# A change to a kernel

A Trainium2 kernel in raw Bass. Each change is traced through the code before it is run; then its result is given, and at the end why.

## The inputs

From the reference program:

~~~python
D_MODEL = 1024
BATCH = 1
SEQ = 256
DEPTH = 2
N_MIXERS = 2
N_ATTN_LAYERS = (DEPTH + 1) // 2
N_GDN_LAYERS = DEPTH // 2
D_FF = 2816
NORM_EPS = 1e-6
ATTN_Q_HEADS = 16
ATTN_KV_HEADS = 4
ATTN_HEAD_DIM = 64
ATTN_GROUP = ATTN_Q_HEADS // ATTN_KV_HEADS
WINDOW = 128
ATTN_BLOCK = 128
ROPE_DIM = ATTN_HEAD_DIM // 4
ROPE_THETA = 500000.0
ATTN_Q_W = ATTN_Q_HEADS * ATTN_HEAD_DIM
ATTN_KV_W = ATTN_KV_HEADS * ATTN_HEAD_DIM
ATTN_IN = ATTN_Q_W + 2 * ATTN_KV_W
GDN_HEADS = 8
GDN_DK = 128
GDN_DV = 128
GDN_CONV = 4
GDN_CHUNK = 64
GDN_QK_W = GDN_HEADS * GDN_DK
GDN_V_W = GDN_HEADS * GDN_DV
GDN_CONV_W = 2 * GDN_QK_W + GDN_V_W
GDN_IN = GDN_CONV_W + GDN_V_W + 2 * GDN_HEADS
kernel_name = "hybrid_swa_sink_gdn_macaron"
_drawn_inputs = setup_inputs
def setup_inputs(seed: int = 0) -> dict:
    key = jax.random.key(seed)
    ks = jax.random.split(key, 24)
    f32 = jnp.float32
    def nrm(k, shape, fan_in):
        return jax.random.normal(k, shape, f32) * (fan_in ** -0.5)
    def gain(k, shape):
        return 1.0 + 0.05 * jax.random.normal(k, shape, f32)
    x = jax.random.normal(ks[0], (BATCH, SEQ, D_MODEL), f32)
    positions = (jnp.arange(SEQ, dtype=jnp.int32)[None, :]
                 + jax.random.randint(ks[1], (BATCH, 1), 0, 4096, dtype=jnp.int32))
    dt = jnp.exp(jax.random.uniform(ks[17], (N_GDN_LAYERS, GDN_HEADS), f32, np.log(1e-3), np.log(1e-1)))
    return {
        "x": x,
        "positions": positions,
        "ffn1_norm": gain(ks[2], (DEPTH, D_MODEL)),
        "ffn1_w_gate_up": nrm(ks[3], (DEPTH, D_MODEL, 2 * D_FF), D_MODEL),
        "ffn1_w_down": nrm(ks[4], (DEPTH, D_FF, D_MODEL), D_FF),
        "mix_norm": gain(ks[5], (DEPTH, D_MODEL)),
        "ffn2_norm": gain(ks[6], (DEPTH, D_MODEL)),
        "ffn2_w_gate_up": nrm(ks[7], (DEPTH, D_MODEL, 2 * D_FF), D_MODEL),
        "ffn2_w_down": nrm(ks[8], (DEPTH, D_FF, D_MODEL), D_FF),
        "attn_w_in": nrm(ks[9], (N_ATTN_LAYERS, D_MODEL, ATTN_IN), D_MODEL),
        "attn_b_in": 0.02 * jax.random.normal(ks[10], (N_ATTN_LAYERS, ATTN_IN), f32),
        "attn_sinks": jax.random.normal(ks[11], (N_ATTN_LAYERS, ATTN_Q_HEADS), f32),
        "attn_w_out": nrm(ks[12], (N_ATTN_LAYERS, ATTN_Q_W, D_MODEL), ATTN_Q_W),
        "attn_b_out": 0.02 * jax.random.normal(ks[13], (N_ATTN_LAYERS, D_MODEL), f32),
        "gdn_w_in": nrm(ks[14], (N_GDN_LAYERS, D_MODEL, GDN_IN), D_MODEL),
        "gdn_conv_w": nrm(ks[15], (N_GDN_LAYERS, GDN_CONV, GDN_CONV_W), GDN_CONV),
        "gdn_A_log": jnp.log(jax.random.uniform(ks[16], (N_GDN_LAYERS, GDN_HEADS), f32, 1.0, 16.0)),
        "gdn_dt_bias": dt + jnp.log(-jnp.expm1(-dt)),
        "gdn_norm_w": gain(ks[18], (N_GDN_LAYERS, GDN_DV)),
        "gdn_w_out": nrm(ks[19], (N_GDN_LAYERS, GDN_V_W, D_MODEL), GDN_V_W),
        "final_norm": gain(ks[20], (D_MODEL,)),
    }
def setup_inputs(seed=0):
    import zlib
    import numpy as np
    out = dict(_drawn_inputs(seed))
    spreads = {}
    factors = {'gdn_norm_w': 2.681}
    for name, (base, spread) in spreads.items():
        noise = np.random.default_rng([zlib.crc32(name.encode()), seed]).standard_normal(out[name].shape)
        drawn = base * np.exp(spread * noise) if base else spread * noise
        out[name] = __import__('jax').numpy.asarray(drawn.astype(out[name].dtype))
    for name, factor in factors.items():
        out[name] = (out[name] * factor).astype(out[name].dtype)
    return out
~~~

## The kernel

This version passes the check below. Parts that the changes do not touch are left out, as marked.

~~~python
from contextlib import ExitStack
import numpy as np
import concourse.bass as bass
from concourse import mybir
ALU = mybir.AluOpType
ACT = mybir.ActivationFunctionType
F32 = mybir.dt.float32
F32R = mybir.dt.float32r
BF16 = mybir.dt.bfloat16
I32 = mybir.dt.int32
AX = mybir.AxisListType.X
P = 128
D = 1024
SEQ = 256
TT = SEQ // P
KT = D // P
DFF = 2816
FC = 256
NCH = DFF // FC
EPS = 1e-6
BANK = 512
# ... lines 22 to 27 stand in the diff
THETA = 500000.0
MASKED = -1e30
# ... lines 30 to 32 left out
CONV = 4
# ... lines 34 to 55 left out
NORM_ROWS, CONV_ROWS = 2 * 3 * KT, CONV * 3 * D // P
def norm_col(e, kt):
    return (e % 3) * 2 * KT + (e // 3) * KT + kt
def quarters(e):
    if e == 6:
        return [(t, half) for t in range(TT) for half in range(2)]
    return [(t, half) for half in range(2) for t in range(TT)]
# ... lines 63 to 112 left out
def build(nc, x, positions, ffn1_norm, ffn1_w_gate_up, ffn1_w_down, mix_norm, ffn2_norm,
# ... lines 114 to 117 left out
    with ctx:
        def sb(name, shape, dt=F32, where=ctx):
            return where.enter_context(nc.sbuf_tensor(name, shape, dt))
        def sem(name):
            return ctx.enter_context(nc.semaphore(name))
# ... lines 123 to 125 left out
        xT_hi, xT_lo = xT[:, :, 0, :], xT[:, :, 1, :]
        w_raw = [sb(f"w_raw{i}", [P, UNIT]) for i in range(RING)]
        w_hi = [sb(f"w_hi{i}", [P, UNIT], F32R) for i in range(RING)]
        w_lo = [sb(f"w_lo{i}", [P, UNIT], F32R) for i in range(RING)]
        y_sb = sb("y_sb", [P, TT, D])
        ident = sb("ident", [P, P])
        rstd_rows = sb("rstd_rows", [P, TT, P])
        norm_cols = sb("norm_cols", [P, NORM_ROWS])
# ... lines 134 to 142 left out
        with ExitStack() as ffn_mem:
            hT_hi = sb("hT_hi", [P, DFF // P * SEQ], F32R, ffn_mem)
            hT_lo = sb("hT_lo", [P, DFF // P * SEQ], F32R, ffn_mem)
            silu_g = [sb(f"silu_g{i}", [P, TT, FC], F32, ffn_mem) for i in range(2)]
# ... lines 147 to 152 stand in the diff
            b_in = sb("b_in", [P, 3 * BANK], F32, att_mem)
            b_out = sb("b_out", [P, D], F32, att_mem)
# ... lines 155 to 180 left out
        with ExitStack() as gdn_mem:
# ... lines 182 to 209 left out
                XT = [sb(f"XT{t}", [P, HG, P], F32, late) for t in range(TT)]
# ... lines 211 to 218 stand in the diff
        ACC = [(6, 7), (0, 1)]
# ... lines 220 to 222 left out
        def enter_bank(e, n, j):
# ... lines 224 to 238 stand in the diff
        split_ready = sem("split_ready")
        unit_done = sem("unit_done")
        x_loaded = [[sem(f"x_loaded{t}_{half}") for half in range(2)] for t in range(TT)]
        rows_loaded = sem("rows_loaded")
        conv_loaded = sem("conv_loaded")
        ident_ready = sem("ident_ready")
        cols_psum = sem("cols_psum")
        cols_ready = sem("cols_ready")
        conv_cols_ready = sem("conv_cols_ready")
# ... lines 248 to 255 stand in the diff
        ssq_ready = sem("ssq_ready")
# ... lines 257 to 366 left out
        def wait_split(eng, u0, i=0):
            eng.wait_ge(split_ready, u0 + 1 + 4 * i)
# ... lines 369 to 389 left out
        def raw_wait(u0, i):
            return 32 * (u0 // RING + (0 if u0 % RING < FIRST else 1)) + 32 * i
        @block.sync
        def _(sp):
# ... lines 394 to 399 stand in the diff
            def gate_up(u0, i, w, kh, c):
# ... lines 401 to 403 left out
            def first_part(u0, j):
                v = ffn1_w_gate_up[0].rearrange("(h t p) (g c n) -> h t c p g n", h=2, t=4, p=P, g=2, c=NCH)
                sp.dma_start(w_raw[u0][:, j * BANK:(j + 1) * BANK].rearrange("p (g n) -> p g n", g=2),
                             v[u0 % 2, j, u0 // 2]).then_inc(part_loaded[u0][j], 16)
# ... lines 408 to 428 left out
            def load_x(t, half):
                at = slice(half * BANK, (half + 1) * BANK)
                sp.dma_start(x_sb[:, t, at], x[0, t * P:(t + 1) * P, at]).then_inc(x_loaded[t][half], 16)
            def load_R(g):
                if g:
                    sp.wait_ge(g_fill, FILLS_G * (g - 1) + FILL_O + TT)
                else:
                    sp.wait_ge(cum_stored, 16)
                for t in range(TT):
                    r = cum_dram[t * GH + HG * g:t * GH + HG * (g + 1), :].rearrange("(o h) n -> o (h n)", o=1)
                    sp.dma_start(Lm[t][:].rearrange("p h n -> p (h n)"),
                                 r.broadcast_to([P, HG * P])).then_inc(R_loaded[t], 16)
# ... lines 441 to 448 stand in the diff
            first_part(1, 1)
            load_x(1, 1)
            first_part(1, 2)
            first_part(1, 3)
            for j in range(4):
                first_part(2, j)
# ... lines 455 to 471 left out
            for t in range(TT):
                for half in range(2):
                    at = slice(half * BANK, (half + 1) * BANK)
                    if (t, half) != (1, 0):
                        sp.wait_ge(y_ready[t][half], 1)
                        sp.dma_start(out[0, t * P:(t + 1) * P, at], y_sb[:, t, at]).then_inc(out_stored, 16)
            sp.wait_ge(out_stored, 16 * 2 * TT)
        @block.gpsimd
        def _(pool):
# ... lines 481 to 488 left out
            pool.wait_ge(unit_done, U_ATT)
# ... lines 490 to 526 left out
            pool.wait_ge(unit_done, U_GDN)
# ... lines 528 to 600 left out
        def _(act):
            def split_hi(u0, i=0):
                act.wait_ge(raw_loaded[u0 % RING], raw_wait(u0, i))
                if u0 >= RING:
                    act.wait_ge(unit_done, u0 - RING + 1 + 4 * i)
                act.activation(w_hi[u0 % RING][:], w_raw[u0 % RING][:], ACT.Copy).then_inc(hi_ready, 1)
            def parts_hi(u0):
                for j in range(4):
                    act.wait_ge(part_loaded[u0][j], 16)
# ... lines 610 to 615 stand in the diff
                act.wait_ge(unit_done, u0 - RING + 1)
                at = slice(j * BANK, (j + 1) * BANK)
                act.activation(w_hi[u0 % RING][:, at], w_raw[u0 % RING][:, at], ACT.Copy).then_inc(
                    piece_hi if j < 3 else hi_ready, 1)
            def square(e, t, src, junk):
                act.activation(junk, src, ACT.Square, accum_out=ssq[:, t:t + 1]).then_inc(ssq_ready, 1)
            def root(n, cols=slice(0, TT)):
                act.wait_ge(inv_ready, n)
                act.activation(rstd[:, cols], inv_ms[:, cols], ACT.Sqrt).then_inc(rstd_ready, 1)
            def enter_hi(e, ns=range(4)):
                for n in ns:
                    t, half = quarters(e)[n]
                    act.wait_ge(xT_psum, 4 * e + n + 1)
                    for j in range(4):
                        kt = 4 * half + j
                        z = act.activation(xT_hi[:, kt, t * P:(t + 1) * P], enter_bank(e, n, j), ACT.Copy,
                                           scale=norm_cols[:, norm_col(e, kt):norm_col(e, kt) + 1])
# ... lines 633 to 639 stand in the diff
                for t in range(TT):
                    act.activation(silu_g[0][:, t, :], bank[FIRST_CHUNK[f][t]][:, 0:FC], ACT.Silu,
                                   scale=rstd[:, t:t + 1]).then_inc(silu_ready, 1)
                split_hi(u + 4)
                split_hi(u + 5)
            def first_hT_hi(f):
                act.wait_ge(rows_psum, ROWS_FFN[f])
                act.activation(rstd_rows[:], bank[FIRST_CHUNK[f][0]][:, 0:TT * P].rearrange("p (t n) -> p t n", t=TT),
                               ACT.Copy).then_inc(rows_ready, 1)
                act.wait_ge(hT_psum, f + 1)
                act.activation(hT_hi[:, 0:BANK], bank[4][:], ACT.Copy).then_inc(hT_hi_ready, 1)
            def gate_chunk(f, j, i):
                u, n, banks = U_FFN[f] + 2 * j, (NCH - 1) * f + j, chunk_banks(f, j)
                act.wait_ge(unit_done, u + 2 + 4 * i)
# ... lines 654 to 661 left out
                act.activation(silu_g[j % 2][:], silu_g[j % 2][:], ACT.Silu).then_inc(g_silu, 1)
                split_hi(u + 5, i)
                act.wait_ge(h_cols, n + 2 * i)
                act.activation(hT_hi[:, bass.ds((j + 2 * i) * BANK, BANK)],
                               h_row[j % 2][:].rearrange("p m n -> p (m n)"), ACT.Copy).then_inc(hT_hi_ready, 1)
# ... lines 667 to 673 stand in the diff
                else:
                    enter_hi(e)
                for t in range(TT):
                    square(e, t, x_sb[:, t, :], y_sb[:, t, :])
                split_hi(u + RING - 1)
                if f == 3:
                    act.wait_ge(unit_done, U_FFN[3])
# ... lines 681 to 683 left out
                act.wait_ge(rstd_ready, RSTD_FFN[f])
                first_chunk(f)
# ... lines 686 to 691 stand in the diff
                    gate_chunk(f, 1, i)
                    gate_chunk(f, 2, i)
                rounds(act, two_chunks)
                for d in range(DOWN_UNITS - 1):
                    if u + GU_UNITS + d + RING < U_END:
                        split_hi(u + GU_UNITS + d + RING)
# ... lines 698 to 700 left out
                    if f == 0 and d == 5:
                        act.wait_ge(angle_ready, 1)
                        act.activation(sincos[:].rearrange("p s t h r -> p (s t h r)"),
# ... lines 704 to 724 stand in the diff
            act.dma_start(b_out[:], attn_b_out[0:1, :].broadcast_to([P, D])).then_inc(a_loaded, 16)
# ... lines 726 to 728 left out
            split_hi(U_ATT + RING - 1)
            root(RSTD_ATT)
            act.activation(spare[:], norm_cols[:, 0:1], ACT.Exp)
            def att_evac(f, dst, src):
                act.wait_ge(a_fill, f + 1)
                act.activation(dst, src, ACT.Copy).then_inc(a_evac, 1)
# ... lines 735 to 745 left out
            for s in range(STEPS + 3):
                for n, (c, t) in enumerate(OUTS):
                    if s == HI_STEP[n]:
                        act.wait_ge(oT_psum, n + 1)
                        act.activation(a_oT_hi[:, 4 * c:4 * c + 4, t * P:(t + 1) * P],
                                       bank[2 * c + t][:].rearrange("p (k n) -> p k n", k=4),
                                       ACT.Copy).then_inc(o_hi_ready, 1)
                if s < len(ITEMS):
# ... lines 754 to 759 left out
                    for h in range(2):
                        z = act.activation(pr[:, h, :], scores[:, h, t * P:(t + 1) * P], ACT.Exp,
                                           scale=DH ** -0.5, bias=sm_nmax[:, s, h:h + 1],
# ... lines 763 to 787 left out
            act.wait_ge(unit_done, U_GDN)
# ... lines 789 to 796 left out
            act.activation(rstd_rows[:], bank[7][:, 0:TT * P].rearrange("p (t n) -> p t n", t=TT),
                           ACT.Copy).then_inc(rows_ready, 1)
            act.wait_ge(wba_zero, 1)
            act.wait_ge(g_loaded, 16 * G_LOADS)
            act.activation(wba_hi, wba[:], ACT.Copy).then_inc(wba_hi_ready, 1)
# ... lines 802 to 816 left out
            def split_hi_part(u0, j):
                act.wait_ge(raw_loaded[u0 % RING], raw_wait(u0, 0))
# ... lines 819 to 840 left out
            for g in range(NG):
# ... lines 842 to 844 left out
                def k_scaled():
                    act.wait_ge(k_scales, g + 1)
                    for h in range(HG):
                        z = act.activation(k_dec[:, h, :], bank[4][:, h * DK:(h + 1) * DK], ACT.Copy,
                                           scale=gates[:, 4, 0, HG * g + h:HG * g + h + 1])
                    z.then_inc(g_evac_k, 1)
                    for h in range(HG):
                        z = act.activation(k_w[:, h, :], bank[5][:, h * DK:(h + 1) * DK], ACT.Copy,
                                           scale=sc[:, 6, 1, h:h + 1])
# ... lines 854 to 890 left out
                def z_gate(t):
                    if g:
                        act.wait_ge(O_final, TT * g)
                    act.activation(y_sb[:, t, 0:HG * DK].rearrange("p (h n) -> p h n", h=HG), bank[t][:].rearrange("p (h n) -> p h n", h=HG),
                                   ACT.Silu, scale=rstd[:, t:t + 1]).then_inc(z_silu, 1)
                act.wait_ge(unit_done, U_GDN + 8 * (g + 1))
                z_gate(0)
                for t in range(TT):
                    act.wait_ge(g_fill, FILLS_G * g + FILL_XO + t + 1)
                    act.activation(XT[t][:, 0:2, :], bank[XT_BANK[t]][:, 0:2 * P].rearrange("p (h n) -> p h n", h=2),
                                   ACT.Copy).then_inc(g_evac_act, 1)
# ... lines 902 to 906 left out
                for n in range(1, nl):
                    for t in range(TT):
                        act.wait_ge(XT_psum, TT * ((nl - 1) * g + n - 1) + t + 1)
                        act.activation(XT[t][:, 0:2, :], bank[XT_BANK[t]][:, 0:2 * P].rearrange("p (h n) -> p h n", h=2),
                                       ACT.Copy).then_inc(XT_copied, 1)
                    if n >= 2:
                        split_hi_part(U_GDN + 8 * g + 10, n - 2)
                    if n <= TT:
                        t = n - 1
                        act.wait_ge(g_fill, FILLS_G * g + FILL_V + t + 1)
                        for h in range(HG):
                            z = act.activation(v_beta[:, t, h, :], bank[4 + t][:, h * DK:(h + 1) * DK], ACT.Copy,
                                               scale=sc[:, 4, t, h:h + 1])
# ... lines 920 to 935 left out
                for t in range(TT):
                    act.wait_ge(g_fill, FILLS_G * g + FILL_O + t + 1)
                    act.activation(g_oT_hi[:, HG * g:HG * (g + 1), t * P:(t + 1) * P],
                                   bank[4 + t][:].rearrange("p (h n) -> p h n", h=HG),
                                   ACT.Copy).then_inc(o_hi_ready, 1)
# ... lines 941 to 948 left out
            def final_scale(t, half):
# ... lines 950 to 952 left out
                act.activation(y_sb[:, t, at], y_sb[:, t, at], ACT.Copy,
                               scale=rstd[:, t:t + 1]).then_inc(y_ready[t][half], 1)
# ... lines 955 to 965 left out
        def _(dve):
# ... lines 967 to 971 left out
            def split_lo(u0, i=0):
                dve.wait_ge(hi_ready, u0 + 1 + 4 * i)
                dve.tensor_tensor(w_lo[u0 % RING][:], w_raw[u0 % RING][:], w_hi[u0 % RING][:].bitcast(F32),
                                  ALU.subtract).then_inc(split_ready, 1)
            def parts_lo(u0):
# ... lines 977 to 986 stand in the diff
                at = slice(j * BANK, (j + 1) * BANK)
                if j < 3:
                    dve.wait_ge(piece_hi, 3 * (n - 6) + j + 1)
                else:
                    dve.wait_ge(hi_ready, u0 + 1)
                z = dve.tensor_tensor(w_lo[u0 % RING][:, at], w_raw[u0 % RING][:, at],
                                      w_hi[u0 % RING][:, at].bitcast(F32), ALU.subtract)
                if j == 3:
                    z.then_inc(split_ready, 1)
            def residual(e, n, factor):
# ... lines 997 to 1002 left out
                else:
                    dve.wait_ge(unit_done, RESIDUAL_UNIT[e - 1])
                dve.scalar_tensor_tensor(x_sb[:, t, half * BANK:(half + 1) * BANK], bank[acc[t][half]][:],
                                         factor, x_sb[:, t, half * BANK:(half + 1) * BANK],
                                         ALU.mult, ALU.add).then_inc(resid_ready, 1)
# ... lines 1008 to 1018 stand in the diff
                        xT_hi[:, kt, t * P:(t + 1) * P].bitcast(F32), ALU.mult, ALU.subtract)
# ... lines 1020 to 1026 stand in the diff
                dve.reciprocal(inv_ms[:, cols], mean_sq[:, cols]).then_inc(inv_ready, 1)
            def first_chunk(f):
                u = U_FFN[f]
                for t in range(TT):
                    dve.wait_ge(silu_ready, TT * f + t + 1)
                    dve.scalar_tensor_tensor(h_row[0][:, t, :], bank[FIRST_CHUNK[f][t]][:, FC:2 * FC], 0.5,
                                             silu_g[0][:, t, :], ALU.mult, ALU.mult).then_inc(h_ready, 1)
                split_lo(u + 4)
                split_lo(u + 5)
            def first_hT_lo(f):
                dve.wait_ge(hT_hi_ready, NCH * f + 1)
                dve.tensor_tensor(hT_lo[:, 0:BANK], bank[4][:], hT_hi[:, 0:BANK].bitcast(F32),
                                  ALU.subtract).then_inc(hT_lo_ready, 1)
                dve.wait_ge(rows_ready, ROWS_FFN[f])
            def gate_chunk(f, j, i):
# ... lines 1042 to 1061 left out
                dve.tensor_tensor(hT_lo[:, at], h[:].rearrange("p m n -> p (m n)"), hT_hi[:, at].bitcast(F32),
                                  ALU.subtract).then_inc(hT_lo_ready, 1)
            def enter(e, factor):
                if e == E_GDN:
                    for n in range(2):
                        residual(e, n, factor)
                    enter_lo(e, 0, range(2))
                    enter_lo(e, 0, range(2, 4))
                    enter_lo(e, 1, range(2))
                    residual(e, 2, factor)
                    enter_lo(e, 1, range(2, 4))
                    residual(e, 3, factor)
                    enter_lo(e, 2)
                    enter_lo(e, 3)
                    split_lo(PHASE_UNIT[e] + 2)
                elif e:
                    for n in range(3):
                        residual(e, n, factor)
                    enter_lo(e, 0)
                    enter_lo(e, 1)
                    residual(e, 3, factor)
                    enter_lo(e, 2)
# ... lines 1084 to 1090 stand in the diff
                    parts_lo(2)
                inverse_rms(TT * (e + 1))
            def ffn(f, factor):
                u = U_FFN[f]
                enter(E_FFN[f], factor)
                split_lo(u + RING - 1)
# ... lines 1097 to 1109 left out
            def angles():
# ... lines 1111 to 1122 left out
                after(dve.tensor_scalar(turns[:], turns[:], ROUND, None, ALU.subtract))
                for part in TURN:
                    after(dve.scalar_tensor_tensor(ang[:], turns[:], -part, ang[:], ALU.mult, ALU.add))
# ... lines 1126 to 1147 stand in the diff
            dve.wait_ge(a_loaded, 16 * A_LOADS)
            dve.tensor_scalar(nsink[:], sink[:], -1.0, None, ALU.mult)
            split_lo(U_ATT + 4)
            dve.wait_ge(unit_done, U_ATT + 2)
# ... lines 1152 to 1176 left out
            def q_bias(c, tiles=range(TT)):
                if c and tiles == (0,):
                    dve.wait_ge(q_tile, 1)
                else:
                    dve.wait_ge(unit_done, U_ATT + 4 + 2 * c)
# ... lines 1182 to 1190 left out
            for s in range(STEPS + 4):
# ... lines 1192 to 1226 left out
                if BIAS_STEP <= s < BIAS_STEP + 4:
                    t, half = (s - BIAS_STEP) // 2, (s - BIAS_STEP) % 2
                    at = slice(half * BANK, (half + 1) * BANK)
                    dve.wait_ge(xT_psum, 4 * E_ATT + 4)
# ... lines 1231 to 1301 left out
            for g in range(NG):
# ... lines 1303 to 1382 left out
                for n, b in enumerate(LEVELS):
# ... lines 1384 to 1395 left out
                    for t in range(TT):
                        dve.wait_ge(Z_psum, TT * (nl * g + n) + t + 1)
                        dve.tensor_tensor(next_halves(X_of[t][y], b, 0), by_next(half_of(X_of[t][x], 0), b),
                                          by_next(bank[Z_BANK[t]][:, 0:2 * P], b), ALU.subtract).then_inc(X_ready, 1)
# ... lines 1400 to 1464 left out
        def _(pe):
            def products(out_ap, a, b, start, stop, **kw):
                pe.matmul(out_ap, a[0], b[0], start=start, stop=False, **kw)
                pe.matmul(out_ap, a[0], b[1], start=False, stop=False, **kw)
                return pe.matmul(out_ap, a[1], b[0], start=False, stop=stop, **kw)
            def x_of(kt, t):
                at = slice(t * P, (t + 1) * P)
                return xT_hi[:, kt, at], xT_lo[:, kt, at]
            def ring(u0, at):
                return w_hi[u0 % RING][:, at], w_lo[u0 % RING][:, at]
            def enter(e, n):
                t, half = quarters(e)[n]
                if e == 0:
                    pe.wait_ge(x_loaded[t][half], 16)
                else:
                    pe.wait_ge(resid_ready, 4 * (e - 1) + n + 1)
# ... lines 1481 to 1510 stand in the diff
                    pe.wait_ge(h_cols, n - 2 + 2 * i)
                elif j == 2:
                    pe.wait_ge(hT_lo_ready, NCH * f + 1)
                for kh in range(2):
                    u0 = u + kh
                    by_parts = u0 < FIRST and not looped(i)
                    if not by_parts:
# ... lines 1518 to 1524 stand in the diff
                        for m in range(4):
                            w = ring(u0, slice(q * BANK + m * P, q * BANK + (m + 1) * P))
                            pe.matmul(banks[m][:], w[0], xT[:, kt, :, :].rearrange("p s n -> p (s n)"),
                                      start=(kt == 0), stop=False, skip_group_check=True)
                            z = pe.matmul(banks[m][:, 0:SEQ], w[1], xT_hi[:, kt, :], start=False,
                                          stop=(kt == KT - 1), skip_group_check=True)
                    z.then_inc(unit_done, 1)
# ... lines 1532 to 1545 left out
            def out_unit(u0, d, n, operand, ready, e, acc=ACC, halfway=None, skip=False):
                wait_split(pe, u0 + d)
                for m, (t, half) in enumerate(quarters(e)):
# ... lines 1549 to 1558 left out
                    if m == 3:
                        z.then_inc(unit_done, 1)
                    elif d == n - 1:
                        z.then_inc(acc_done, 1)
                        if m == 2 and e != 6:
                            enter(e, 1)
            def hT(kt, t):
# ... lines 1566 to 1577 stand in the diff
                rounds(pe, two_chunks)
                pe.wait_ge(h_cols, (NCH - 1) * (f + 1) - 1)
                for d in range(DOWN_UNITS):
                    out_unit(U_FFN[f] + GU_UNITS, d, DOWN_UNITS, hT,
                             lambda kt, t: pe.wait_ge(hT_lo_ready, NCH * f + kt // 2 + 1), e_next, ACC_OF[e_next])
            def warm(count):
# ... lines 1584 to 1594 stand in the diff
                    pe.wait_ge(a_evac, f - 1)
                return bank[4 + f % 2]
            def a_fill4(f, sources):
                b = a_bank(f)
                for n, s in enumerate(sources):
                    z = pe.transpose(b[:, n * P:(n + 1) * P], s, ident[:])
                z.then_inc(a_fill, 1)
            def q_part(ms):
                for m in ms:
# ... lines 1604 to 1611 left out
                    elif m > 7 and j == 3:
                        z.then_inc(unit_done, 1)
# ... lines 1614 to 1649 left out
            for s in range(STEPS):
# ... lines 1651 to 1673 left out
                for n, items in enumerate(FILLS):
                    t, p = ITEMS[items[0]]
                    if PV_STEP[n] == s:
# ... lines 1677 to 1679 left out
                        else:
                            pe.wait_ge(band_split, BAND_FILLS.index(n) + 1)
# ... lines 1682 to 1694 left out
            for d in range(2):
                for j in range(2):
                    z = out_part(1, 0, d, j)
                z.then_inc(unit_done, 1)
# ... lines 1699 to 1721 left out
            def channel_unit(u0, kh, banks, e=None, part=range(4 * HG)):
                wait_split(pe, u0)
                if e is not None:
                    pe.wait_ge(xT_lo_ready, 4 * e + quarters(e).index((TT - 1, kh)) + 1)
                for m in part:
# ... lines 1727 to 1733 left out
                    if m == 4 * HG - 1:
                        z.then_inc(unit_done, 1)
            def rstd_in_rows():
                pe.wait_ge(rstd_ready, RSTD_GDN)
                for t in range(TT):
                    z = pe.matmul(bank[7][:, t * P:(t + 1) * P], rstd[:, t:t + 1].broadcast_to([P, P]), ident[:],
                                  start=True, stop=True)
                z.then_inc(rows_psum, 1)
            def entered_channel_unit(u0, kh, banks):
                wait_split(pe, u0)
                for j in range(4):
                    kt = 4 * kh + j
# ... lines 1746 to 1752 stand in the diff
                        z = products(bank[banks[h // 2]][:, (h % 2) * SEQ:(h % 2 + 1) * SEQ],
                                     ring(u0, slice(j * BANK + h * P, j * BANK + (h + 1) * P)),
                                     (xT_hi[:, kt, :], xT_lo[:, kt, :]),
                                     start=(kt == 0 and h % 2 == 0), stop=(kt == KT - 1), skip_group_check=True)
                    if j == 3:
                        z.then_inc(unit_done, 1)
                    elif kh == 0 and j < 2:
                        enter(E_GDN, 2 + j)
            def by_quarters(u0, banks, part):
                for m in part:
# ... lines 1763 to 1767 left out
                    if m == 4 * HG - 1:
                        z.then_inc(unit_done, 1)
# ... lines 1770 to 1964 left out
~~~

## The check

Each version is built for the chip and then run in the instruction-level simulator with its race detector on. The run must end, and the outputs must be finite and agree with the reference within bounds. A version can fail by a data race, a semaphore race, a deadlock, NaN or inf, wrong values, a read of memory that it has not written, or a refusal by the build. The simulator fills memory that was never written with NaN and refuses most reads of bytes that still belong to an earlier tile.

## Change 1, to the kernel above

~~~diff
--- before.py
+++ after.py
@@ -22,6 +22,9 @@
 UNIT = 2048
 RING = 4
 FIRST = 3
+ENTRIES = 5
+def entry(n, j):
+    return j + 1 if n == 1 else n + 2
 HQ, HKV, DH = 16, 4, 64
 PAIRS = HQ // 2
 ROT = 8
@@ -147,6 +150,7 @@
             h_row = [sb(f"h_row{i}", [P, TT, FC], F32, ffn_mem) for i in range(2)]
             final_w = sb("final_w", [P, D], F32, ffn_mem)
             norm_rows, conv_rows = h_row[1][0:NORM_ROWS, 0, 0:P], h_row[1][0:CONV_ROWS, 1, 0:P]
+            x_first = silu_g[0][:].rearrange("p t n -> p (t n)").rearrange("p (k n) -> p k n", k=4)
         with ExitStack() as att_mem:
             a_oT_hi = sb("a_oT_hi", [P, KT, SEQ], F32R, att_mem)
             a_oT_lo = sb("a_oT_lo", [P, KT, SEQ], F32R, att_mem)
@@ -211,8 +215,8 @@
             AT = [y_sb[:, t, D // 2:D].rearrange("p (h n) -> p h n", h=HG) for t in range(TT)]
             X_of = [[X[t], Lm[t]] for t in range(TT)]
         bank = [ctx.enter_context(nc.psum_tensor(f"bank{i}", [P, BANK], F32)) for i in range(8)]
-        FIRST_BANKS = [4, 0, 1, 3]
-        ENTER_BANKS = {0: (4, 6), 1: (4, 2), 2: (4, 2), 3: (4, 6), 5: (4, 2)}
+        FIRST_BANKS = [(4, 0, 1, 3), (6, 7, 0, 1)]
+        ENTER_BANKS = {1: (4, 2), 2: (4, 2), 3: (4, 6), 5: (4, 2)}
         FIRST_CHUNK = [(2, 3), (6, 7), (2, 3), (6, 7)]
         CHUNKS = [[(6, 7, 0, 1), (2, 3, 4, 5)], [(0, 1, 2, 3), (4, 5, 6, 7)],
                   [(6, 7, 0, 1), (2, 3, 4, 5)], [(0, 1, 2, 3), (4, 5, 6, 7)]]
@@ -224,15 +228,19 @@
             t, half = quarters(e)[n]
             if e == E_GDN:
                 return bank[((4, 5), (6, 0), (4, 4), (5, 5))[n][j // 2]][:, j * P:(j + 1) * P]
-            if e == 0 and n == 0:
-                return bank[FIRST_BANKS[j]][:, 0:P]
+            if e == 0 and n < 2:
+                return bank[FIRST_BANKS[n][j]][:, 0:P]
+            if e == 0:
+                return bank[((5, 4), (6, 7))[n - 2][j // 2]][:, j * P:(j + 1) * P]
             return bank[ENTER_BANKS[e][t] + half][:, j * P:(j + 1) * P]
         def chunk_banks(f, j):
             return [bank[b] for b in CHUNKS[f][0 if j % 2 else 1]]
         raw_loaded = [sem(f"raw_loaded{i}") for i in range(RING)]
         part_loaded = [[sem(f"part_loaded{u}_{j}") for j in range(4)] for u in range(FIRST)]
-        first_hi = sem("first_hi")
-        first_split = sem("first_split")
+        x_turned = sem("x_turned")
+        x_scaled = sem("x_scaled")
+        entry_hi = sem("entry_hi")
+        entry_lo = sem("entry_lo")
         part_hi = sem("part_hi")
         part_split = sem("part_split")
         hi_ready = sem("hi_ready")
@@ -248,8 +256,6 @@
         resid_ready = sem("resid_ready")
         rows_psum = sem("rows_psum")
         rows_ready = sem("rows_ready")
-        early_hi = sem("early_hi")
-        early_lo = sem("early_lo")
         xT_psum = sem("xT_psum")
         xT_hi_ready = sem("xT_hi_ready")
         xT_lo_ready = sem("xT_lo_ready")
@@ -394,6 +400,8 @@
             def load(u0, i, src):
                 if u0 >= RING or looped(i):
                     wait_split(sp, u0 - RING, i)
+                if u0 == RING:
+                    sp.wait_ge(unit_done, 1)
                 for half in range(2):
                     dst, s = src(half)
                     sp.dma_start(dst(w_raw[u0 % RING]), s).then_inc(raw_loaded[u0 % RING], 16)
@@ -441,8 +449,8 @@
             load_x(0, 0)
             first_part(0, 0)
             first_part(0, 1)
+            first_part(0, 2)
             load_x(1, 0)
-            first_part(0, 2)
             first_part(0, 3)
             load_x(0, 1)
             first_part(1, 0)
@@ -610,6 +618,12 @@
                     at = slice(j * BANK, (j + 1) * BANK)
                     act.activation(w_hi[u0][:, at], w_raw[u0][:, at], ACT.Copy).then_inc(
                         part_hi if j < 3 else hi_ready, 1)
+            def first_weights_hi(js):
+                for j in js:
+                    act.wait_ge(part_loaded[0][j], 16)
+                    at = slice(j * BANK, (j + 1) * BANK)
+                    act.activation(w_hi[0][:, at], w_raw[0][:, at], ACT.Copy).then_inc(
+                        part_hi if j < 3 else hi_ready, 1)
             def piece_hi_part(n, j):
                 u0 = U_ATT + n
                 act.wait_ge(raw_loaded[u0 % RING], raw_wait(u0, 0))
@@ -633,7 +647,9 @@
                         if j == 3:
                             z.then_inc(xT_hi_ready, 1)
                         elif e == E_GDN and n < 2 and j == 1:
-                            z.then_inc(early_hi, 1)
+                            z.then_inc(entry_hi, 1)
+                        elif e == 0 and (n == 1 or j == 1):
+                            z.then_inc(entry_hi, 1)
             def first_chunk(f):
                 u = U_FFN[f]
                 act.wait_ge(unit_done, u + 2)
@@ -667,7 +683,10 @@
             def ffn(f):
                 e, u = E_FFN[f], U_FFN[f]
                 if f == 0:
-                    enter_hi(e, range(1, 3))
+                    first_weights_hi(range(3))
+                    enter_hi(e, range(1, 2))
+                    first_weights_hi(range(3, 4))
+                    enter_hi(e, range(2, 3))
                     parts_hi(1)
                     enter_hi(e, range(3, 4))
                     parts_hi(2)
@@ -686,6 +705,9 @@
                 if f == 0:
                     act.wait_ge(cols_psum, 2)
                     act.activation(conv_cols[:], bank[5][:, 0:CONV_ROWS], ACT.Copy).then_inc(conv_cols_ready, 1)
+                    act.activation(norm_cols[:, 2 * KT:NORM_ROWS],
+                                   bank[5][:, CONV_ROWS + 2 * KT:CONV_ROWS + NORM_ROWS],
+                                   ACT.Copy).then_inc(cols_ready, 1)
                 def two_chunks(i):
                     if not looped(i):
                         first_hT_hi(f)
@@ -704,21 +726,23 @@
                                        ang[:].rearrange("p s t a -> p (s t a)"), ACT.Sin).then_inc(rope_ready, 1)
             for n, w in enumerate([ffn1_norm, mix_norm, ffn2_norm]):
                 act.dma_start(norm_rows[n * 2 * KT:(n + 1) * 2 * KT, :],
-                              w.rearrange("l (t p) -> (l t) p", p=P)).then_inc(rows_loaded, 16)
+                              w.rearrange("l (t p) -> (l t) p", p=P)).then_inc(conv_loaded if n else rows_loaded, 16)
             act.dma_start(conv_rows,
                           gdn_conv_w[0].rearrange("j (t p) -> (j t) p", p=P)).then_inc(conv_loaded, 16)
             act.wait_ge(cols_psum, 1)
-            act.activation(norm_cols[:], bank[7][:, 0:NORM_ROWS], ACT.Copy).then_inc(cols_ready, 1)
+            act.activation(norm_cols[:, 0:2 * KT], bank[7][:, 0:2 * KT], ACT.Copy).then_inc(cols_ready, 1)
             act.wait_ge(cols_ready, 1)
-            act.wait_ge(xT_psum, 1)
             for j in range(4):
-                act.activation(xT_hi[:, j, 0:P], bank[FIRST_BANKS[j]][:, 0:P], ACT.Copy,
-                               scale=norm_cols[:, norm_col(0, j):norm_col(0, j) + 1]).then_inc(
-                                   first_hi if j < 3 else xT_hi_ready, 1)
-                act.wait_ge(part_loaded[0][j], 16)
-                at = slice(j * BANK, (j + 1) * BANK)
-                act.activation(w_hi[0][:, at], w_raw[0][:, at], ACT.Copy).then_inc(first_hi if j < 3 else hi_ready, 1)
+                if j < 3:
+                    act.wait_ge(x_turned, j + 1)
+                else:
+                    act.wait_ge(xT_psum, 1)
+                act.activation(x_first[:, j, :], enter_bank(0, 0, j), ACT.Copy,
+                               scale=norm_cols[:, norm_col(0, j):norm_col(0, j) + 1]).then_inc(x_scaled, 1)
+            act.wait_ge(x_scaled, 4)
+            act.activation(xT_hi[:, 0:4, 0:P], x_first, ACT.Copy).then_inc(xT_hi_ready, 1)
             ffn(0)
+            act.wait_ge(cols_ready, 2)
             enter_hi(E_ATT)
             act.wait_ge(unit_done, U_ATT)
             act.dma_start(b_in[:], attn_b_in[0:1, :].broadcast_to([P, 3 * BANK])).then_inc(a_loaded, 16)
@@ -977,10 +1001,19 @@
                 for j in range(4):
                     at = slice(j * BANK, (j + 1) * BANK)
                     if j < 3:
-                        dve.wait_ge(part_hi, 3 * (u0 - 1) + j + 1)
+                        dve.wait_ge(part_hi, 3 * u0 + j + 1)
                     else:
                         dve.wait_ge(hi_ready, u0 + 1)
                     dve.tensor_tensor(w_lo[u0][:, at], w_raw[u0][:, at], w_hi[u0][:, at].bitcast(F32),
+                                      ALU.subtract).then_inc(part_split if j < 3 else split_ready, 1)
+            def first_weights_lo(js):
+                for j in js:
+                    at = slice(j * BANK, (j + 1) * BANK)
+                    if j < 3:
+                        dve.wait_ge(part_hi, j + 1)
+                    else:
+                        dve.wait_ge(hi_ready, 1)
+                    dve.tensor_tensor(w_lo[0][:, at], w_raw[0][:, at], w_hi[0][:, at].bitcast(F32),
                                       ALU.subtract).then_inc(part_split if j < 3 else split_ready, 1)
             def piece_lo_part(n, j):
                 u0 = U_ATT + n
@@ -1008,11 +1041,15 @@
             def enter_lo(e, n, js=range(4)):
                 t, half = quarters(e)[n]
                 if e == E_GDN and js[-1] < 2:
-                    dve.wait_ge(early_hi, n + 1)
-                else:
+                    dve.wait_ge(entry_hi, ENTRIES + n + 1)
+                elif e:
                     dve.wait_ge(xT_hi_ready, 4 * e + n + 1)
                 for j in js:
                     kt = 4 * half + j
+                    if e == 0 and j < (3 if n == 1 else 2):
+                        dve.wait_ge(entry_hi, entry(n, j))
+                    elif e == 0:
+                        dve.wait_ge(xT_hi_ready, n + 1)
                     z = dve.scalar_tensor_tensor(
                         xT_lo[:, kt, t * P:(t + 1) * P], enter_bank(e, n, j),
                         norm_cols[:, norm_col(e, kt):norm_col(e, kt) + 1],
@@ -1020,7 +1057,9 @@
                     if j == 3:
                         z.then_inc(xT_lo_ready, 1)
                     elif e == E_GDN and n % 2:
-                        z.then_inc(early_lo, 1)
+                        z.then_inc(entry_lo, 1)
+                    elif e == 0 and (n == 1 or j == 1):
+                        z.then_inc(entry_lo, 1)
             def inverse_rms(count, cols=slice(0, TT)):
                 dve.wait_ge(ssq_ready, count)
                 after(dve.tensor_scalar(mean_sq[:, cols], ssq[:, cols], 1.0 / D, EPS, ALU.mult, ALU.add))
@@ -1084,7 +1123,9 @@
                     enter_lo(e, 3)
                     split_lo(PHASE_UNIT[e] + 2)
                 else:
+                    first_weights_lo(range(3))
                     enter_lo(e, 1)
+                    first_weights_lo(range(3, 4))
                     enter_lo(e, 2)
                     parts_lo(1)
                     enter_lo(e, 3)
@@ -1126,22 +1167,9 @@
                 after(dve.tensor_scalar(ang[:, 1], ang[:, 1], TWO_PI / 4, None, ALU.add))
                 dve.tensor_scalar(ang[:], ang[:], PI_BELOW, -PI_BELOW, ALU.min, ALU.max).then_inc(angle_ready, 1)
             dve.wait_ge(cols_ready, 1)
-            for j in range(4):
-                at = slice(j * BANK, (j + 1) * BANK)
-                if j < 3:
-                    dve.wait_ge(first_hi, 2 * j + 1)
-                else:
-                    dve.wait_ge(xT_hi_ready, 1)
-                z = dve.scalar_tensor_tensor(xT_lo[:, j, 0:P], bank[FIRST_BANKS[j]][:, 0:P],
-                                             norm_cols[:, norm_col(0, j):norm_col(0, j) + 1],
-                                             xT_hi[:, j, 0:P].bitcast(F32), ALU.mult, ALU.subtract)
-                if j < 3:
-                    dve.wait_ge(first_hi, 2 * j + 2)
-                else:
-                    z.then_inc(xT_lo_ready, 1)
-                    dve.wait_ge(hi_ready, 1)
-                dve.tensor_tensor(w_lo[0][:, at], w_raw[0][:, at], w_hi[0][:, at].bitcast(F32),
-                                  ALU.subtract).then_inc(first_split if j < 3 else split_ready, 1)
+            dve.wait_ge(xT_hi_ready, 1)
+            dve.tensor_tensor(xT_lo[:, 0:4, 0:P], x_first, xT_hi[:, 0:4, 0:P].bitcast(F32),
+                              ALU.subtract).then_inc(xT_lo_ready, 1)
             ffn(0, None)
             enter(E_ATT, 0.5)
             split_lo(U_ATT + RING - 1)
@@ -1481,30 +1509,55 @@
                 for j in range(4):
                     kt = 4 * half + j
                     z = pe.transpose(enter_bank(e, n, j), x_sb[:, t, kt * P:(kt + 1) * P], ident[:])
+                    if (e, n) == (0, 0) and j < 3:
+                        z.then_inc(x_turned, 1)
                 z.then_inc(xT_psum, 1)
             def in_unit(u0, i, kh, banks, e=None):
                 by_parts = u0 < FIRST and not looped(i)
                 if not by_parts:
                     wait_split(pe, u0, i)
                 for t in range(TT):
-                    if e is not None and (e or kh or t):
+                    if e:
                         pe.wait_ge(xT_lo_ready, 4 * e + quarters(e).index((t, kh)) + 1)
                     for j in range(4):
+                        if e == 0 and j < 2:
+                            pe.wait_ge(entry_lo, entry(quarters(e).index((t, kh)), j))
+                        elif e == 0:
+                            pe.wait_ge(xT_lo_ready, quarters(e).index((t, kh)) + 1)
                         if by_parts and t == 0:
-                            if j < 3 and u0 == 0:
-                                pe.wait_ge(first_split, j + 1)
-                            elif j < 3:
-                                pe.wait_ge(part_split, 3 * (u0 - 1) + j + 1)
+                            if j < 3:
+                                pe.wait_ge(part_split, 3 * u0 + j + 1)
                             else:
                                 wait_split(pe, u0)
                         z = products(bank[banks[t]][:], x_of(4 * kh + j, t), ring(u0, slice(j * BANK, (j + 1) * BANK)),
                                      start=(kh == 0 and j == 0), stop=(kh == 1 and j == 3))
-                        if e == 0 and kh == 0 and t == 0 and j != 1:
-                            enter(e, max(j, 1))
+                        if e == 0 and t == 0 and j == 0:
+                            enter(e, 3)
                     if t == TT - 1:
                         z.then_inc(unit_done, 1)
                     if e and kh == 0:
                         enter(e, 2 + t)
+            def first_unit():
+                first, second = FIRST_CHUNK[0]
+                for j in range(4):
+                    pe.wait_ge(x_scaled, j + 1)
+                    pe.wait_ge(part_loaded[0][j], 16)
+                    pe.matmul(bank[first][:], x_first[:, j, :], w_raw[0][:, j * BANK:(j + 1) * BANK],
+                                  start=(j == 0), stop=False)
+                    if j == 2:
+                        enter(0, 1)
+                for j in range(4):
+                    if j < 3:
+                        pe.wait_ge(entry_lo, j + 1)
+                        pe.wait_ge(part_split, j + 1)
+                    else:
+                        pe.wait_ge(xT_lo_ready, 2)
+                        wait_split(pe, 0)
+                    z = products(bank[second][:], x_of(j, 1), ring(0, slice(j * BANK, (j + 1) * BANK)),
+                                 start=(j == 0), stop=False)
+                    if j == 1:
+                        enter(0, 2)
+                z.then_inc(unit_done, 1)
             def gate_chunk(f, j, i):
                 u, n, banks = U_FFN[f] + 2 * j, (NCH - 1) * f + j, chunk_banks(f, j)
                 if looped(i):
@@ -1518,7 +1571,7 @@
                         wait_split(pe, u0, i)
                     for q in range(4):
                         if by_parts and q < 3:
-                            pe.wait_ge(part_split, 3 * (u0 - 1) + q + 1)
+                            pe.wait_ge(part_split, 3 * u0 + q + 1)
                         elif by_parts:
                             wait_split(pe, u0)
                         kt = 4 * kh + q
@@ -1566,12 +1619,15 @@
                 at = slice(kt * SEQ + t * P, kt * SEQ + (t + 1) * P)
                 return hT_hi[:, at], hT_lo[:, at]
             def ffn(f, e_next):
-                for kh in range(2):
+                if f == 0:
+                    first_unit()
+                for kh in range(1 if f == 0 else 0, 2):
                     in_unit(U_FFN[f] + kh, 0, kh, FIRST_CHUNK[f], E_FFN[f])
                 if f == 0:
-                    pe.wait_ge(conv_loaded, 16)
-                    pe.transpose(bank[5][:, 0:CONV_ROWS], conv_rows,
-                                 ident[0:CONV_ROWS, 0:CONV_ROWS]).then_inc(cols_psum, 1)
+                    pe.wait_ge(conv_loaded, 16 * 3)
+                    pe.transpose(bank[5][:, 0:CONV_ROWS], conv_rows, ident[0:CONV_ROWS, 0:CONV_ROWS])
+                    pe.transpose(bank[5][:, CONV_ROWS:CONV_ROWS + NORM_ROWS], norm_rows,
+                                 ident[0:NORM_ROWS, 0:NORM_ROWS]).then_inc(cols_psum, 1)
                 def two_chunks(i):
                     gate_chunk(f, 1, i)
                     gate_chunk(f, 2, i)
@@ -1584,11 +1640,12 @@
                 for n in range(count):
                     pe.transpose(bank[5][:, 0:P], ident[:], ident[:])
             pe.wait_ge(ident_ready, 1)
-            warm(14)
-            pe.wait_ge(rows_loaded, 16 * 3)
-            pe.transpose(bank[7][:, 0:NORM_ROWS], norm_rows, ident[0:NORM_ROWS, 0:NORM_ROWS]).then_inc(cols_psum, 1)
+            warm(7)
+            pe.wait_ge(rows_loaded, 16)
+            pe.transpose(bank[7][:, 0:2 * KT], norm_rows[0:2 * KT, :],
+                         ident[0:2 * KT, 0:2 * KT]).then_inc(cols_psum, 1)
             enter(0, 0)
-            warm(6)
+            warm(2)
             ffn(0, E_ATT)
             def a_bank(f):
                 if f >= 2:
@@ -1746,7 +1803,7 @@
                     if kh and j == 3:
                         rstd_in_rows()
                     if j < 3:
-                        pe.wait_ge(early_lo, 3 * kh + j + 1)
+                        pe.wait_ge(entry_lo, ENTRIES + 3 * kh + j + 1)
                     else:
                         pe.wait_ge(xT_lo_ready, 4 * E_GDN + 2 * kh + 2)
                     for h in range(HG):
~~~

### Trace

**1. The hunks, in order.**
- `ENTRIES = 5`; `entry(n, j)` gives j+1 for n=1, else n+2.
- `x_first`: a [P,4,128] view of `silu_g[0]`.
- `FIRST_BANKS` has two rows; e=0 quarters 2 and 3 use banks (5,4), (6,7).
- `first_hi`, `first_split`, `early_hi`, `early_lo` give way to `x_turned`, `x_scaled`, `entry_hi`, `entry_lo`.
- SP `load`: waits `unit_done` 1 at u0=4. `first_part(0, 2)` moves before `load_x(1, 0)`.
- ACT: `first_weights_hi`, `entry_hi` increments, new `ffn(0)` order, late copy of `norm_cols[:, 16:48]` from bank 5, two row loads move to `conv_loaded`, `x_first` prologue, wait `cols_ready` 2.
- DVE: `part_hi` counts become 3·u0, `first_weights_lo`, `enter_lo` waits, one prologue subtract.
- PE: `x_turned`, `in_unit` waits, `first_unit` (banks 2, 3), `part_split` counts, second transpose into bank 5, fewer `warm`, GDN wait offset by `ENTRIES`.

**2. Bank map for e=0.** `quarters(0)` is n0=(0,0), n1=(1,0), n2=(0,1), n3=(1,1).
- n0: banks 4,0,1,3. n1: banks 6,7,0,1. All at columns 0:128.
- n2: j0,j1 in bank 5 (0:256); j2,j3 in bank 4 (256:512).
- n3: j0,j1 in bank 6; j2,j3 in bank 7.
- `first_unit` accumulates in bank 2 (t=0), then bank 3 (t=1).

**3. Counts.** Do the new totals match the waits?
- `entry_hi`: n1 j0..2 give 1,2,3; n2 j1 gives 4; n3 j1 gives 5. `entry(2,j)`=4 and `entry(3,j)`=5. The total equals `ENTRIES`, so GDN waits are 6 and 7.
- `entry_lo` rises at the same points to 5. GDN n=1 j0..2 gives 6..8 and n=3 gives 9..11, matching `ENTRIES + 3 * kh + j + 1`.
- `part_hi`, `part_split`: unit 0 gives 1..3, unit 1 4..6, unit 2 7..9, matching `3 * u0 + j + 1`.
- `hi_ready` and `split_ready` reach 1, 2, 3 for units 0, 1, 2. `xT_psum` rises in order n0..n3.
- `conv_loaded`: three DMAs, wait 48, the full count. `rows_loaded`: one DMA, wait 16.

All agree.

**4. Prologue on PE and ACT.** Bank 7 receives the 16 norm columns, and ACT copies them (`cols_ready` 1). `norm_col(0, kt)` = kt lies inside 0:16. ACT reads bank 4 after `x_turned` 1 while PE writes banks 0, 1, 3 and 5, which are other banks. Banks 0, 1, 3 follow at `x_turned` 2, 3 and `xT_psum` 1. `act.wait_ge(x_scaled, 4)` covers ACT's own reread of `x_first`. DVE reads `x_first` after `xT_hi_ready` 1, which follows that wait.

**5. `enter(0, 1)` overwrites banks 6, 7, 0, 1.** Has ACT finished with them? It is issued at j=2, after `pe.wait_ge(x_scaled, 3)`, which covers the reads of banks 4, 0, 1. The bank 7 copy signalled `cols_ready` 1, which ACT awaited before any `x_scaled` increment. DVE no longer reads these banks for n0. Ordered.

**6. Bank 3 and the new matmul.** The first `products` into bank 3 follows `x_scaled` 4 from the first loop, so ACT's read is complete. The new matmul takes `x_first` (float32, SBUF, [128,128]) and `w_raw[0]` (float32, 512 columns) into one bank. Both operands have one dtype and N=512 fills one bank, the limit in the Trainium skill, "PSUM — Partial Sum Buffer". `part_loaded[0][j]` 16 covers the weights. Value: scaled xᵀ times raw weights for kt 0..3, the same sum the hi/lo split approximated.

**7. n1 hi and lo.** Do ACT and DVE meet in a bank? DVE reads bank 6 after `entry_hi` 1, while ACT is on 7, 0, 1. Each j has its own bank. j3 waits `xT_hi_ready` 2. No shared bank.

**8. `enter(0, 2)` writes banks 5 and 4.** Bank 4's reader ended at `x_scaled` 1. Bank 5 held only `warm` writes from PE. ACT reads after `xT_psum` 3. DVE reads bank 5 after `entry_hi` 4, attached to ACT's j1. ACT's j0 carries no increment, but the same PSUM page calls the ScalarE queue strict FIFO and says engine-attached updates fire on completion. ACT is then in bank 4; DVE enters bank 4 only at `xT_hi_ready` 3.

**9. `enter(0, 3)` writes banks 6, 7.** It sits in `in_unit` (kh=1) after `first_unit`, which waited `entry_lo` 1, 2, 3 and `xT_lo_ready` 2. Every n1 read is covered. Reading follows the pattern of step 8 with `entry_hi` 5 and `xT_hi_ready` 4.

**10. Accumulation flags.** Bank 2 starts at j=0 and bank 3 at j=0 of the second loop. `in_unit` kh=1 continues with `start=False` and stops at j=3. No transpose lands in banks 2 or 3 in between, so no written-bits are cleared.

**11. Deadlock?**
- PE's first loop needs `x_scaled` and DMAs only. `enter(0, 1)` needs `load_x(1, 0)`, still issued.
- ACT: weights 0..2, n1 (`xT_psum` 2, issued at j=2), weight 3, n2 (`xT_psum` 3, issued after `entry_lo` 2 and `part_split` 2), unit 1, n3, unit 2.
- DVE mirrors this order.
- `enter(0, 3)` needs `entry_lo` 4 and `part_split` 4. These come from `enter_lo(0, 2)` and `parts_lo(1)`, both ahead of `enter_lo(0, 3)`; ACT's `parts_hi(1)` precedes n3.
- SP's new wait precedes the unit 4 load, and unit 0 needs only loads issued earlier.

No cycle.

**12. Reuse of `w_raw[0]` and `x_first`.** PE now reads `w_raw[0]`; `sp.wait_ge(unit_done, 1)` holds the reload until the last matmul of `first_unit`. The Trainium skill, "TensorE: Matmul & The Clock Gate", states that matmuls finish in program order. The Silu into `silu_g[0]` waits `unit_done` u+2 = 2. That covers PE's reads, and DVE's read through `xT_lo_ready` 2, which PE awaited.

**13. Late transposes into bank 5.** NORM_ROWS = 48 and CONV_ROWS = 96, so columns 0:144 fit. DVE's n2 reads are covered by `entry_lo` 4 and `xT_lo_ready` 3. `norm_rows` is complete at `conv_loaded` 48. Source columns 112:144 map to `norm_cols[:, 16:48]`. Both ACT copies follow `cols_psum` 2.

**14. Does PE rewrite bank 5 before the new copy ends?** Chunk 2 uses banks (2,3,4,5). It waits `hT_lo_ready` 1, which needs `hT_hi_ready` 1 from `first_hT_hi`, issued on ACT after both copies. That closes bank 5. `norm_rows` in `h_row[1]` is now read later, but before PE's chunk 1 matmuls, on whose results the `h_row[1]` writes depend; those lines are left out.

**15. Readers of `norm_cols[:, 16:48]`.** ACT waits `cols_ready` 2 before `enter_hi(E_ATT)`. DVE waits `xT_hi_ready` 5, which follows. DVE's earlier `cols_ready` 1 can only be met by the first copy, since the second depends on DVE's later work.

**16. Weighing.** Counts agree, every bank reuse closes on a wait, and no cycle appears. The riskiest new access is PE's read of `w_raw[0]` against the unit 4 reload, closed by `sp.wait_ge(unit_done, 1)`. The remaining doubt is the builder's view of one group mixing float32 and float32r matmuls; the Trainium skill does not say. The forecast is a pass.

Verdict before the run: it passes the check (chance of passing: 80 in 100).

### Result

The version passed the check. It also gave the right result on a Trainium2 chip.

## Why change 1 passed

A near version failed with a data race:

~~~text
PsumBankConflict: PSUM bank conflict (core 0): DVE READ(bank6) and the earlier Activation READ(bank6) both use PSUM bank 6, partitions 0-31, and nothing orders them: the earlier instruction is Activation instruction #17 and engine DVE is only synchronized with Activation instructions through #14.
Prior Instruction I-918 : ACT Activation out=[dt.float32r@xT_set+1664:[[4096, 128], [1, 128]]] in=[dt.float32@bank6_set+384:[[512, 128], [1, 128]], 0, dt.float32@norm_cols_set+3:[[48, 128], [1, 1]], 0] func=ActivationFunctionType.Copy  update:S[xT_hi_ready]++1
[cut]
~~~

From that version to this one (the hunks that bear on the fault; 3 others are left out):

~~~diff
--- before.py
+++ after.py
@@ -23,5 +23,7 @@
 RING = 4
 FIRST = 3
-ENTRIES = 9
+ENTRIES = 5
+def entry(n, j):
+    return j + 1 if n == 1 else n + 2
 HQ, HKV, DH = 16, 4, 64
 PAIRS = HQ // 2
@@ -214,6 +216,6 @@
             X_of = [[X[t], Lm[t]] for t in range(TT)]
         bank = [ctx.enter_context(nc.psum_tensor(f"bank{i}", [P, BANK], F32)) for i in range(8)]
-        FIRST_BANKS = [4, 0, 1, 3]
-        ENTER_BANKS = {0: (4, 6), 1: (4, 2), 2: (4, 2), 3: (4, 6), 5: (4, 2)}
+        FIRST_BANKS = [(4, 0, 1, 3), (6, 7, 0, 1)]
+        ENTER_BANKS = {1: (4, 2), 2: (4, 2), 3: (4, 6), 5: (4, 2)}
         FIRST_CHUNK = [(2, 3), (6, 7), (2, 3), (6, 7)]
         CHUNKS = [[(6, 7, 0, 1), (2, 3, 4, 5)], [(0, 1, 2, 3), (4, 5, 6, 7)],
@@ -227,6 +229,8 @@
             if e == E_GDN:
                 return bank[((4, 5), (6, 0), (4, 4), (5, 5))[n][j // 2]][:, j * P:(j + 1) * P]
-            if e == 0 and n == 0:
-                return bank[FIRST_BANKS[j]][:, 0:P]
+            if e == 0 and n < 2:
+                return bank[FIRST_BANKS[n][j]][:, 0:P]
+            if e == 0:
+                return bank[((5, 4), (6, 7))[n - 2][j // 2]][:, j * P:(j + 1) * P]
             return bank[ENTER_BANKS[e][t] + half][:, j * P:(j + 1) * P]
         def chunk_banks(f, j):
@@ -645,5 +649,5 @@
                         elif e == E_GDN and n < 2 and j == 1:
                             z.then_inc(entry_hi, 1)
-                        elif e == 0:
+                        elif e == 0 and (n == 1 or j == 1):
                             z.then_inc(entry_hi, 1)
             def first_chunk(f):
@@ -1043,6 +1047,6 @@
                 for j in js:
                     kt = 4 * half + j
-                    if e == 0 and j < 3:
-                        dve.wait_ge(entry_hi, 3 * (n - 1) + j + 1)
+                    if e == 0 and j < (3 if n == 1 else 2):
+                        dve.wait_ge(entry_hi, entry(n, j))
                     elif e == 0:
                         dve.wait_ge(xT_hi_ready, n + 1)
~~~

The weakest place is quarter n=1 of the first entry, where DVE starts its `xT_lo` reads while ACT is still writing `xT_hi` from PSUM. The rule comes from the Trainium skill, "PSUM — Partial Sum Buffer": two engines on one bank and quadrant collide, reads against reads included, even at different columns.

In the near version `ENTER_BANKS` held `0: (4, 6)`, so all four blocks of quarter (1,0) lay in bank 6. DVE's block j, for j below 3, waited only for `entry_hi` at `3 * (n - 1) + j + 1`, which is ACT's block j. The message names ACT's fourth block: `bank6_set+384` is column 3·128, `norm_cols_set+3` is kt 3, and it updates `xT_hi_ready`. DVE was synchronized through #14 and this read is #17, so the DVE read is likely block 0. Message and skill page agree.

Here `FIRST_BANKS[1]` = `(6, 7, 0, 1)` gives each block of n=1 its own bank. Quarters 2 and 3 put two blocks in a bank, `((5, 4), (6, 7))`. `entry_hi` rises only at `j == 1` there, and `dve.wait_ge(entry_hi, entry(n, j))` holds DVE until ACT has left that bank; blocks 2 and 3 wait for `xT_hi_ready`. The kernel before the change kept (4, 6) safely, because `enter_lo` waited for the whole quarter on `xT_hi_ready`.

The trace in hindsight. The forecast was right. Steps 7 to 9 decided it: one bank per block for n=1, and DVE held to `entry_hi` 4 and 5 before banks 5 and 6. The counts of step 3 recount to 5 for `entry_hi` and `entry_lo`, and to 6..11 for the GDN waits on `entry_lo`. The result settles the doubt of step 16: the build accepted float32 and float32r matmuls in one group, and the chip run gave right values. Step 14 rested on left-out lines for `h_row[1]`, and step 11 on left-out SP lines; the pass shows no fault there.

To carry over. When a change lets one engine start reading a PSUM result block by block while another engine is still reading later blocks, map every block to its bank. Check that each wait covers the other engine's last read of that bank, since two reads at different columns of one bank and quadrant still collide.
